# Start-up ordering between the two-part constant load and the rotary-table generator in a two-block fused transformer kernel

A Trainium2 kernel in raw Bass, reviewed for correctness before it was run.

## The reference

~~~python
import jax, jax.numpy as jnp
from jax import lax
import numpy as np
import math
D_MODEL = 2048
BATCH = 1
SEQ = 256
DEPTH = 1
PLE_DIM = 256
ATTN_HEADS = 16
ATTN_KV_HEADS = 4
ATTN_HEAD_DIM = 64
ATTN_GROUP = ATTN_HEADS // ATTN_KV_HEADS
ATTN_Q_WIDTH = ATTN_HEADS * ATTN_HEAD_DIM
ATTN_KV_WIDTH = ATTN_KV_HEADS * ATTN_HEAD_DIM
WINDOW = 128
ATTN_BLOCK = 128
ROPE_THETA = 10000.0
HGRN_WIDTH = D_MODEL // 2
HGRN_EXPAND = 128
HGRN_HEADS = HGRN_WIDTH // HGRN_EXPAND
HGRN_DK = HGRN_EXPAND
HGRN_DV = HGRN_WIDTH // HGRN_HEADS
HGRN_CHUNK = 64
D_FF = ((8 * D_MODEL + 3 * 256 - 1) // (3 * 256)) * 256
RMS_EPS = 1e-6
IN_SIZES = (ATTN_Q_WIDTH, ATTN_KV_WIDTH, ATTN_KV_WIDTH,
            HGRN_HEADS * HGRN_DK, HGRN_HEADS * HGRN_DK, HGRN_HEADS * HGRN_DV, HGRN_HEADS * HGRN_DV,
            D_MODEL, D_MODEL)
IN_WIDTH = sum(IN_SIZES)
def rms_norm(x, gain):
    xf = x.astype(jnp.float32)
    y = xf * lax.rsqrt(jnp.mean(xf * xf, axis=-1, keepdims=True) + RMS_EPS)
    return (y * gain.astype(jnp.float32)).astype(x.dtype)
def rotary(t, positions):
    half = t.shape[-1] // 2
    inv_freq = ROPE_THETA ** (-jnp.arange(half, dtype=jnp.float32) / half)
    ang = positions.astype(jnp.float32)[..., None] * inv_freq
    cos = jnp.cos(ang)[:, :, None, :]
    sin = jnp.sin(ang)[:, :, None, :]
    t1 = t[..., :half].astype(jnp.float32)
    t2 = t[..., half:].astype(jnp.float32)
    return jnp.concatenate([t1 * cos - t2 * sin, t2 * cos + t1 * sin], axis=-1).astype(t.dtype)
def sliding_window_attention(q, k, v, sinks):
    B, S, _, D = q.shape
    nb = S // ATTN_BLOCK
    qb = q.reshape(B, nb, ATTN_BLOCK, ATTN_KV_HEADS, ATTN_GROUP, D)
    def band(t):
        tp = jnp.pad(t, ((0, 0), (ATTN_BLOCK, 0), (0, 0), (0, 0)))
        tb = tp.reshape(B, nb + 1, ATTN_BLOCK, ATTN_KV_HEADS, D)
        return jnp.concatenate([tb[:, :-1], tb[:, 1:]], axis=2)
    kb, vb = band(k), band(v)
    scores = jnp.einsum('bnqhgd,bnkhd->bnhgqk', qb, kb,
                        preferred_element_type=jnp.float32) * (D ** -0.5)
    qi = jnp.arange(ATTN_BLOCK)[:, None] + ATTN_BLOCK
    ki = jnp.arange(2 * ATTN_BLOCK)[None, :]
    local = (ki <= qi) & (qi - ki < WINDOW)
    not_pad = (jnp.arange(nb) > 0)[:, None, None] | (ki >= ATTN_BLOCK)[None]
    valid = local[None] & not_pad
    scores = jnp.where(valid[None, :, None, None], scores, -jnp.inf)
    sink = jnp.broadcast_to(
        sinks.astype(jnp.float32).reshape(1, 1, ATTN_KV_HEADS, ATTN_GROUP, 1, 1),
        scores.shape[:-1] + (1,))
    probs = jax.nn.softmax(jnp.concatenate([scores, sink], axis=-1), axis=-1)[..., :-1]
    out = jnp.einsum('bnhgqk,bnkhd->bnqhgd', probs.astype(v.dtype), vb)
    return out.reshape(B, S, ATTN_HEADS * D)
def hgrn2_recurrence(q, f_logit, i, lb):
    B, S = q.shape[0], q.shape[1]
    nc = S // HGRN_CHUNK
    lb = lb.astype(jnp.float32)
    z = f_logit.astype(jnp.float32)
    log_f = jnp.log(lb + (1.0 - lb) * jax.nn.sigmoid(z))
    k = (1.0 - lb) * jax.nn.sigmoid(-z)
    qf = jax.nn.silu(q.astype(jnp.float32)) * (HGRN_DK ** -0.5)
    vf = i.astype(jnp.float32)
    def to_chunks(t):
        return t.reshape(B, nc, HGRN_CHUNK, HGRN_HEADS, t.shape[-1]).transpose(1, 0, 3, 2, 4)
    qc, kc, vc = to_chunks(qf), to_chunks(k), to_chunks(vf)
    bc = jnp.cumsum(to_chunks(log_f), axis=3)
    causal = jnp.tril(jnp.ones((HGRN_CHUNK, HGRN_CHUNK), dtype=bool))
    def step(state, inp):
        q_c, k_c, v_c, b_c = inp
        b_last = b_c[:, :, -1:, :]
        o_inter = jnp.einsum('bhtk,bhkv->bhtv', q_c * jnp.exp(b_c), state)
        diff = b_c[:, :, :, None, :] - b_c[:, :, None, :, :]
        decay = jnp.exp(jnp.where(causal[:, :, None], diff, -jnp.inf))
        scores = jnp.einsum('bhtk,bhsk,bhtsk->bhts', q_c, k_c, decay)
        o_intra = jnp.einsum('bhts,bhsv->bhtv', scores, v_c)
        new_state = (jnp.exp(b_last[:, :, 0, :])[..., None] * state
                     + jnp.einsum('bhsk,bhsv->bhkv', k_c * jnp.exp(b_last - b_c), v_c))
        return new_state, o_inter + o_intra
    state0 = jnp.zeros((B, HGRN_HEADS, HGRN_DK, HGRN_DV), jnp.float32)
    _, o = lax.scan(step, state0, (qc, kc, vc, bc))
    return o.transpose(1, 0, 3, 2, 4).reshape(B, S, HGRN_HEADS, HGRN_DV).astype(q.dtype)
def first_inputs(seed: int = 0) -> dict:
    key = jax.random.key(seed)
    ks = jax.random.split(key, 20)
    def dense(k, fan_in, fan_out):
        return jax.random.normal(k, (DEPTH, fan_in, fan_out), jnp.float32) * fan_in ** -0.5
    def gain(k, n):
        return 1.0 + 0.02 * jax.random.normal(k, (DEPTH, n), jnp.float32)
    return {
        "x": jax.random.normal(ks[0], (BATCH, SEQ, D_MODEL), jnp.float32),
        "p": jax.random.normal(ks[1], (DEPTH, BATCH, SEQ, PLE_DIM), jnp.float32),
        "positions": jnp.broadcast_to(jnp.arange(SEQ, dtype=jnp.int32), (BATCH, SEQ)),
        "g_mix_pre": gain(ks[2], D_MODEL),
        "w_in": dense(ks[3], D_MODEL, IN_WIDTH),
        "attn_sinks": jax.random.normal(ks[4], (DEPTH, ATTN_HEADS), jnp.float32),
        "hgrn_lb_logits": 0.5 * jax.random.normal(ks[5], (DEPTH + 1, HGRN_HEADS * HGRN_DK), jnp.float32),
        "hgrn_gnorm": gain(ks[6], HGRN_DV),
        "w_attn_branch": dense(ks[7], ATTN_Q_WIDTH, D_MODEL),
        "w_hgrn_branch": dense(ks[8], HGRN_HEADS * HGRN_DV, D_MODEL),
        "w_out": dense(ks[9], D_MODEL, D_MODEL),
        "g_mix_post": gain(ks[10], D_MODEL),
        "g_ffn_pre": gain(ks[11], D_MODEL),
        "w_gate_up": dense(ks[12], D_MODEL, 2 * D_FF),
        "w_down": dense(ks[13], D_FF, D_MODEL),
        "g_ffn_post": gain(ks[14], D_MODEL),
        "g_ple_pre": gain(ks[15], D_MODEL),
        "w_ple_gate": dense(ks[16], D_MODEL, D_MODEL),
        "w_ple_proj": dense(ks[17], PLE_DIM, D_MODEL),
        "g_ple_post": gain(ks[18], D_MODEL),
    }
def first_block(x, p, positions, g_mix_pre, w_in, attn_sinks, hgrn_lb_logits, hgrn_gnorm,
              w_attn_branch, w_hgrn_branch, w_out, g_mix_post, g_ffn_pre, w_gate_up, w_down,
              g_ffn_post, g_ple_pre, w_ple_gate, w_ple_proj, g_ple_post):
    B, S, _ = x.shape
    split_at = np.cumsum(IN_SIZES)[:-1].tolist()
    lb_all = jnp.cumsum(jax.nn.softmax(hgrn_lb_logits.astype(jnp.float32), axis=0), axis=0)
    for layer in range(DEPTH):
        h = rms_norm(x, g_mix_pre[layer])
        proj = h @ w_in[layer]
        aq, ak, av, hq, hf, hi, hg, gate_a, gate_b = jnp.split(proj, split_at, axis=-1)
        aq = rotary(aq.reshape(B, S, ATTN_HEADS, ATTN_HEAD_DIM), positions)
        ak = rotary(ak.reshape(B, S, ATTN_KV_HEADS, ATTN_HEAD_DIM), positions)
        av = av.reshape(B, S, ATTN_KV_HEADS, ATTN_HEAD_DIM)
        y_attn = sliding_window_attention(aq, ak, av, attn_sinks[layer])
        o = hgrn2_recurrence(hq.reshape(B, S, HGRN_HEADS, HGRN_DK),
                             hf.reshape(B, S, HGRN_HEADS, HGRN_DK),
                             hi.reshape(B, S, HGRN_HEADS, HGRN_DV),
                             lb_all[layer].reshape(HGRN_HEADS, HGRN_DK))
        o = rms_norm(o, hgrn_gnorm[layer]) * jax.nn.silu(hg.reshape(B, S, HGRN_HEADS, HGRN_DV))
        y_hgrn = o.reshape(B, S, HGRN_HEADS * HGRN_DV)
        merged = (jax.nn.sigmoid(gate_a) * (y_attn @ w_attn_branch[layer])
                  + jax.nn.sigmoid(gate_b) * (y_hgrn @ w_hgrn_branch[layer]))
        x = x + rms_norm(merged @ w_out[layer], g_mix_post[layer])
        h = rms_norm(x, g_ffn_pre[layer])
        gate, up = jnp.split(h @ w_gate_up[layer], 2, axis=-1)
        x = x + rms_norm((jax.nn.silu(gate) * up) @ w_down[layer], g_ffn_post[layer])
        ple_gate = jax.nn.sigmoid(rms_norm(x, g_ple_pre[layer]) @ w_ple_gate[layer])
        e = (p[layer].astype(x.dtype) @ w_ple_proj[layer]) * ple_gate
        x = x + rms_norm(e, g_ple_post[layer])
    return x
DEPTH_2 = 2
D_FOURIER = D_MODEL // 2
FOURIER_GROUPS = 8
FOURIER_GROUP_DIM = D_FOURIER // FOURIER_GROUPS
V_HEAD_DIM = 128
D_ATTN = D_MODEL // 2
N_HEADS = D_ATTN // V_HEAD_DIM
QK_NOPE_DIM = 128
QK_ROPE_DIM = 64
QK_HEAD_DIM = QK_NOPE_DIM + QK_ROPE_DIM
Q_LORA_RANK = D_MODEL // 4
KV_LORA_RANK = D_MODEL // 8
D_MIX = D_FOURIER + D_ATTN
IN_SPLITS = (D_FOURIER, D_FOURIER, Q_LORA_RANK, KV_LORA_RANK, QK_ROPE_DIM, D_ATTN)
D_IN = sum(IN_SPLITS)
Q_BLOCK = 128
NORM_EPS = 1e-6
DEEPNORM_ALPHA = (2 * DEPTH_2) ** 0.25
DEEPNORM_BETA = (8 * DEPTH_2) ** -0.25
def _layernorm(x, g=None, b=None):
    xf = x.astype(jnp.float32)
    mu = jnp.mean(xf, axis=-1, keepdims=True)
    var = jnp.mean(jnp.square(xf - mu), axis=-1, keepdims=True)
    y = (xf - mu) * lax.rsqrt(var + NORM_EPS)
    if g is not None:
        y = y * g.astype(jnp.float32) + b.astype(jnp.float32)
    return y.astype(x.dtype)
def _rmsnorm(x, g):
    xf = x.astype(jnp.float32)
    y = xf * lax.rsqrt(jnp.mean(jnp.square(xf), axis=-1, keepdims=True) + NORM_EPS)
    return (y * g.astype(jnp.float32)).astype(x.dtype)
def _rope_tables(positions, dtype):
    inv_freq = ROPE_THETA ** (-jnp.arange(0, QK_ROPE_DIM, 2, dtype=jnp.float32) / QK_ROPE_DIM)
    ang = positions.astype(jnp.float32)[..., None] * inv_freq
    return jnp.cos(ang).astype(dtype), jnp.sin(ang).astype(dtype)
def _apply_rope(x, cos, sin):
    x1, x2 = jnp.split(x, 2, axis=-1)
    return jnp.concatenate([x1 * cos - x2 * sin, x2 * cos + x1 * sin], axis=-1)
def _fourier_mix(u, w_fmix):
    B, S, _ = u.shape
    ug = u.reshape(B, S, FOURIER_GROUPS, FOURIER_GROUP_DIM).astype(jnp.float32)
    f = jnp.real(jnp.fft.fftn(ug, axes=(1, 3), norm="ortho")).astype(u.dtype)
    y = jnp.einsum("bsgc,gcd->bsgd", f, w_fmix)
    return y.reshape(B, S, D_FOURIER)
def _mla_attention(q_nope, q_rope, k_nope, k_rope, v):
    B, S, H, _ = q_nope.shape
    nb = S // Q_BLOCK
    scale = 1.0 / math.sqrt(QK_HEAD_DIM)
    qn = q_nope.reshape(B, nb, Q_BLOCK, H, QK_NOPE_DIM).transpose(1, 0, 2, 3, 4)
    qr = q_rope.reshape(B, nb, Q_BLOCK, H, QK_ROPE_DIM).transpose(1, 0, 2, 3, 4)
    def block(args):
        qn_b, qr_b = args
        s = (jnp.einsum("bqhd,bkhd->bhqk", qn_b, k_nope)
             + jnp.einsum("bqhr,bkr->bhqk", qr_b, k_rope)).astype(jnp.float32) * scale
        p = jax.nn.softmax(s, axis=-1).astype(v.dtype)
        return jnp.einsum("bhqk,bkhd->bqhd", p, v)
    o = lax.map(block, (qn, qr))
    return o.transpose(1, 0, 2, 3, 4).reshape(B, S, H * V_HEAD_DIM)
def second_inputs(seed: int = 0) -> dict:
    key = jax.random.key(seed)
    ks = jax.random.split(key, 16)
    f32 = jnp.float32
    x = jax.random.normal(ks[0], (BATCH, SEQ, D_MODEL), f32)
    c = jax.random.normal(ks[1], (BATCH, D_MODEL), f32)
    offs = jax.random.randint(ks[2], (BATCH, 1), 0, SEQ, dtype=jnp.int32)
    positions = (jnp.arange(SEQ, dtype=jnp.int32)[None, :] + offs).astype(jnp.int32)
    w_ada = jax.random.normal(ks[3], (DEPTH_2, D_MODEL, 3 * D_MODEL), f32) * D_MODEL ** -0.5
    b_ada = 0.02 * jax.random.normal(ks[4], (DEPTH_2, 3 * D_MODEL), f32)
    w_in = jax.random.normal(ks[5], (DEPTH_2, D_MODEL, D_IN), f32) * D_MODEL ** -0.5
    q_norm = 1.0 + 0.02 * jax.random.normal(ks[6], (DEPTH_2, Q_LORA_RANK), f32)
    w_q_b = jax.random.normal(ks[7], (DEPTH_2, Q_LORA_RANK, N_HEADS * QK_HEAD_DIM), f32) * Q_LORA_RANK ** -0.5
    kv_norm = 1.0 + 0.02 * jax.random.normal(ks[8], (DEPTH_2, KV_LORA_RANK), f32)
    w_kv_b = jax.random.normal(ks[9], (DEPTH_2, KV_LORA_RANK, N_HEADS * (QK_NOPE_DIM + V_HEAD_DIM)), f32) * KV_LORA_RANK ** -0.5
    w_fmix = jax.random.normal(ks[10], (DEPTH_2, FOURIER_GROUPS, FOURIER_GROUP_DIM, FOURIER_GROUP_DIM), f32) * FOURIER_GROUP_DIM ** -0.5
    w_out = jax.random.normal(ks[11], (DEPTH_2, D_MIX, D_MODEL), f32) * (D_MIX ** -0.5 * DEEPNORM_BETA)
    ln_g = 1.0 + 0.02 * jax.random.normal(ks[12], (DEPTH_2, D_MODEL), f32)
    ln_b = 0.02 * jax.random.normal(ks[13], (DEPTH_2, D_MODEL), f32)
    return {"x": x, "c": c, "positions": positions, "w_ada": w_ada, "b_ada": b_ada,
            "w_in": w_in, "q_norm": q_norm, "w_q_b": w_q_b, "kv_norm": kv_norm,
            "w_kv_b": w_kv_b, "w_fmix": w_fmix, "w_out": w_out, "ln_g": ln_g, "ln_b": ln_b}
def second_block(x, c, positions, w_ada, b_ada, w_in, q_norm, w_q_b, kv_norm, w_kv_b,
              w_fmix, w_out, ln_g, ln_b):
    B, S, D = x.shape
    cos, sin = _rope_tables(positions, x.dtype)
    cos_q, sin_q = cos[:, :, None, :], sin[:, :, None, :]
    c_act = jax.nn.silu(c)
    split_pts = list(np.cumsum(IN_SPLITS)[:-1])
    for l in range(DEPTH_2):
        mod = c_act @ w_ada[l] + b_ada[l]
        shift, scale, gate = jnp.split(mod, 3, axis=-1)
        h = _layernorm(x) * (1.0 + scale[:, None, :]) + shift[:, None, :]
        p = h @ w_in[l]
        u_f, z_f, cq, ckv, k_r, z_a = jnp.split(p, split_pts, axis=-1)
        y_f = _fourier_mix(u_f, w_fmix[l]) * jax.nn.silu(z_f)
        q = (_rmsnorm(cq, q_norm[l]) @ w_q_b[l]).reshape(B, S, N_HEADS, QK_HEAD_DIM)
        q_nope, q_rope = q[..., :QK_NOPE_DIM], _apply_rope(q[..., QK_NOPE_DIM:], cos_q, sin_q)
        kv = (_rmsnorm(ckv, kv_norm[l]) @ w_kv_b[l]).reshape(B, S, N_HEADS, QK_NOPE_DIM + V_HEAD_DIM)
        k_nope, v = kv[..., :QK_NOPE_DIM], kv[..., QK_NOPE_DIM:]
        k_rope = _apply_rope(k_r, cos, sin)
        y_a = _mla_attention(q_nope, q_rope, k_nope, k_rope, v) * jax.nn.silu(z_a)
        y = jnp.concatenate([y_f, y_a], axis=-1) @ w_out[l]
        x = _layernorm(DEEPNORM_ALPHA * x + gate[:, None, :] * y, ln_g[l], ln_b[l])
    return x
def setup_inputs(seed=0):
    out = dict(first_inputs(seed))
    for name, value in second_inputs(seed + 1).items():
        if name != "x":
            out[name + "_2"] = value
    return out
def reference(
    x, p, positions, g_mix_pre, w_in, attn_sinks, hgrn_lb_logits, hgrn_gnorm, w_attn_branch,
    w_hgrn_branch, w_out, g_mix_post, g_ffn_pre, w_gate_up, w_down, g_ffn_post, g_ple_pre,
    w_ple_gate, w_ple_proj, g_ple_post, c_2, positions_2, w_ada_2, b_ada_2, w_in_2, q_norm_2,
    w_q_b_2, kv_norm_2, w_kv_b_2, w_fmix_2, w_out_2, ln_g_2, ln_b_2,
):
    x = first_block(
        x, p, positions, g_mix_pre, w_in, attn_sinks, hgrn_lb_logits, hgrn_gnorm, w_attn_branch,
        w_hgrn_branch, w_out, g_mix_post, g_ffn_pre, w_gate_up, w_down, g_ffn_post, g_ple_pre,
        w_ple_gate, w_ple_proj, g_ple_post,
    )
    return second_block(
        x, c_2, positions_2, w_ada_2, b_ada_2, w_in_2, q_norm_2, w_q_b_2, kv_norm_2, w_kv_b_2,
        w_fmix_2, w_out_2, ln_g_2, ln_b_2,
    )
_drawn_inputs = setup_inputs
def setup_inputs(seed=0):
    import zlib
    import numpy as np
    out = dict(_drawn_inputs(seed))
    spreads = {}
    factors = {'attn_sinks': 3.077,
     'hgrn_gnorm': 3.795,
     'g_mix_post': 3.887,
     'g_ffn_pre': 3.934,
     'g_ffn_post': 5.387,
     'g_ple_pre': 8.0,
     'g_ple_post': 5.672,
     'b_ada_2': 8.0,
     'q_norm_2': 8.0,
     'w_q_b_2': 4.884,
     'kv_norm_2': 8.0}
    for name, (base, spread) in spreads.items():
        noise = np.random.default_rng([zlib.crc32(name.encode()), seed]).standard_normal(out[name].shape)
        drawn = base * np.exp(spread * noise) if base else spread * noise
        out[name] = __import__('jax').numpy.asarray(drawn.astype(out[name].dtype))
    for name, factor in factors.items():
        out[name] = (out[name] * factor).astype(out[name].dtype)
    return out
~~~

## The kernel before

This version read memory that it had not written, or went out of bounds:

~~~text
RuntimeError: Attempt to read data for sbuf tensor cst (id: 6) accessed memory that's uninitialized
~~~

Parts that the change does not touch are left out, as marked.

~~~python
from contextlib import ExitStack
from collections import deque
import numpy as np
import concourse.bass as bass
from concourse import mybir
F32 = mybir.dt.float32
F32R = mybir.dt.float32r
I32 = mybir.dt.int32
ALU = mybir.AluOpType
ACTF = mybir.ActivationFunctionType
AX = mybir.AxisListType
P = 128
D = 2048
DFF = 5632
NRAW = 4
NSPL = 4
LEAD = 3
SLACK = 4.5
EPS = 1e-6
MAGIC = 12582912.0
ALPHA = 4.0 ** 0.25
TWO_PI = 2.0 * np.pi
# ... lines 23 to 26 left out
LEVELS = (64, 32, 16, 8, 4, 2, 1)
K_ID, K_U, K_ONE, K_AM, K_HM = 0, 128, 256, 384, 640
K_IF = K_HM + 64 * len(LEVELS)
K_MH = K_IF + 32
K_N = K_MH + 4
# ... lines 32 to 94 left out
FPARTS = ((0, 4), (4, 8), (8, 11))
# ... lines 96 to 114 left out
def program(nc, A, out):
    es = ExitStack()
    with es:
        def sb(name, shape, dt=F32):
            return es.enter_context(nc.sbuf_tensor(name, shape, dt))
        def sem(name):
            return es.enter_context(nc.semaphore(name))
        CST = sb("cst", [P, K_N])
        COLS = sb("cols", [P, 80])
        BCOL = sb("bcol", [P, 96])
        MOD = sb("mod", [P, 96])
        ROPE = sb("rope", [P, 2, 2, 2, 32])
        ST = sb("st", [P, 256])
        RAW = sb("raw", [P, NRAW, 1024])
        WH = sb("wh", [P, NSPL, 1024], F32R)
        WL = sb("wl", [P, NSPL, 1024], F32R)
        HH = sb("hh", [P, 16, 256], F32R)
        HL = sb("hl", [P, 16, 256], F32R)
        AH = sb("ah", [P, 16, 256], F32R)
        AL = sb("al", [P, 16, 256], F32R)
        AR = sb("arena", [P, 88 * 256])
        BANK = [es.enter_context(nc.psum_tensor(f"bank{i}", [P, 512], F32)) for i in range(8)]
# ... lines 137 to 183 left out
        IDN = CST[:, K_ID:K_ID + P]
        ONES = CST[:, K_ONE:K_ONE + P]
# ... lines 186 to 314 left out
        CS_ = [kb(o, 3)[:, 0:2 * 258].rearrange("p (k n) -> p k n", k=2) for o in (61, 48)]
        CC_ = [kb(o, 1) for o in (60, 52)]
        WF_ = [kb(o, 4).rearrange("p (g n) -> p g n", g=8) for o in (56, 53)]
        AB = kb(80, 8).rearrange("p (s g n) -> p s g n", s=2, g=8)
        def prefetch(l, rel, tk):
            q = "pool"
            CS, CC, WF = CS_[l], CC_[l], WF_[l]
# ... lines 322 to 353 left out
        H, Y = Split(HH, HL), Split(AH, AL)
        ALL = list(range(16))
# ... lines 356 to 358 left out
        STG = kb(2, 1)[0:16, 0:128]
        t_stg = dma("sp", STG, A["g_mix_pre"].rearrange("a (r c) -> (a r) c", c=P), "stg", [])
        t_x = [[dma("sp", X0[:, :, c:c + 256], xd[:, :, c:c + 256], f"x0{c}", []) for c in (0, 256)]]
        STK, STB = kb(0, 1)[:, 0:128], kb(0, 1)[:, 128:256]
# ... lines 363 to 370 left out
        NSTK = at
        t_stk = dma("pool", STB[0:96, :], A["b_ada_2"].rearrange("a (r c) -> (a r) c", c=P), "stk", [])
        POSI, POSF = kb(1, 1)[0:4, 0:128].bitcast(I32), kb(1, 1)[0:4, 128:256]
# ... lines 374 to 379 left out
        POS = ST[:, 248:252]
        LBR = kb(32, 8).rearrange("p (a n) -> p a n", a=2)
        SINK = ST[:, 232:248]
        GN = ST[:, 96:224]
# ... lines 384 to 390 left out
        WORK = {}
# ... lines 392 to 431 left out
        ADA = [kb(80, 4), kb(84, 4)]
# ... lines 433 to 505 left out
        CCOL = COLS[:, 48:64]
# ... lines 507 to 594 left out
                    held_out[0] = False
                    between()
                at_once(g)
                flush()
            elif evac is not None:
                (sides if name == "pproj" else chain).append(evac(acc, t, done, *args))
        def tr_split(nat, toks, dst, kts, scale=None, bias=None, tmp=None, tmp_rel=None, res=None, late=0.0):
            if not isinstance(toks, list):
                toks = [toks]
            parts = []
            for k0 in range(0, len(kts), 2):
                kk = kts[k0:k0 + 2]
                if not parts:
                    (bk,) = yield from banks(1, toks, late=late)
                elif free:
                    (bk,) = yield from banks(1)
                else:
                    for z in parts:
                        put_split(*z)
                    parts = []
                    (bk,) = yield from banks(1)
                b = BANK[bk]
                for q in range(len(kk)):
                    for m in range(2):
                        f = q == 0 and m == 0
                        t = tr(b[:, q * 256 + m * P:q * 256 + (m + 1) * P],
                               nat[:, m, (k0 + q) * P:(k0 + q + 1) * P],
                               toks if f else None, bank_rel[bk] if f else None,
                               sig=(q == len(kk) - 1 and m == 1))
                if res is not None:
                    res["pe"] = t
                parts.append((bk, t, dst, kk, k0, scale, bias, tmp, tmp_rel))
            yield
            for z in parts:
                put_split(*z)
            yield
        def put_split(bk, t, dst, kk, k0, scale, bias, tmp, tmp_rel):
            wr = [dst.read[k] for k in kk]
            n = len(kk)
            assert kk == list(range(kk[0], kk[0] + n))
            hi, lo = dst.hi[:, kk[0]:kk[0] + n, :], dst.lo[:, kk[0]:kk[0] + n, :]
            ps = BANK[bk][:, 0:n * 256].rearrange("p (k t) -> p k t", k=n)
            if bias is not None:
                T = tmp[(k0 // 2) % 2]
                r = tmp_rel.get((k0 // 2) % 2)
                for q in range(n):
                    o = T[:, q * 256:(q + 1) * 256]
                    if q:
                        ta = act(o, ps[:, q, :], ACTF.Identity, t, r, scale=scale[k0 + q], bias=bias[k0 + q])
                    else:
                        tv = ts(o, ps[:, q, :], scale[k0 + q], bias[k0 + q], ALU.mult, ALU.add, t, r)
                give(bk, [ta, tv])
                T = T.rearrange("p (k t) -> p k t", k=2)[:, 0:n, :]
                th = act(hi, T, ACTF.Copy, ta, tv, wr)
                tl = tt(lo, T, hi.bitcast(F32), ALU.subtract, th, wr)
                tmp_rel[(k0 // 2) % 2] = tl
            elif scale is not None:
                for q in range(n):
                    th = act(hi[:, q, :], ps[:, q, :], ACTF.Copy, t, wr, scale=scale[k0 + q])
                for q in range(n):
                    tl = stt(lo[:, q, :], ps[:, q, :], scale[k0 + q], hi[:, q, :].bitcast(F32),
                             ALU.mult, ALU.subtract, th)
                give(bk, tl)
            else:
                th = act(hi, ps, ACTF.Copy, t, wr)
                tl = tt(lo, ps, hi.bitcast(F32), ALU.subtract, th)
                give(bk, tl)
            for k in kk:
                dst.tok[k] = tl
                dst.high[k] = th
        def tr_half(nat, toks, dst, kts, m, scale, bias=None, tmp=None, tmp_rel=None, res=None):
            n = len(kts)
            (bk,) = yield from banks(1, toks)
            for q in range(n):
                t = tr(BANK[bk][:, q * P:(q + 1) * P], nat[:, q * P:(q + 1) * P], toks if q == 0 else None,
                       bank_rel[bk] if q == 0 else None, sig=(q == n - 1))
            if res is not None:
                res["pe"] = t
            yield
            while any(dst.lent[k // 4] for k in kts):
                yield
            wr = [dst.read[k] for k in kts]
            hi = dst.hi[:, kts[0]:kts[0] + n, m * P:(m + 1) * P]
            lo = dst.lo[:, kts[0]:kts[0] + n, m * P:(m + 1) * P]
            ps = BANK[bk][:, 0:n * P].rearrange("p (k t) -> p k t", k=n)
            if bias is None:
                for q in range(n):
                    th = act(hi[:, q, :], ps[:, q, :], ACTF.Copy, t, wr, scale=scale[q])
                for q in range(n):
                    tl = stt(lo[:, q, :], ps[:, q, :], scale[q], hi[:, q, :].bitcast(F32), ALU.mult, ALU.subtract, th)
                give(bk, tl)
            else:
                T = tmp.rearrange("p (k t) -> p k t", k=n)
                tm = []
                for q in range(n):
                    if q < 2:
                        t1 = act(T[:, q, :], ps[:, q, :], ACTF.Identity, t, tmp_rel.get(id(tmp)), scale=scale[q],
                                 bias=bias[q])
                    else:
                        t2 = ts(T[:, q, :], ps[:, q, :], scale[q], bias[q], ALU.mult, ALU.add, t1,
                                tmp_rel.get(id(tmp)))
                tm = [t1, t2]
                give(bk, t2)
                th = act(hi, T, ACTF.Copy, tm, wr)
                tl = tt(lo, T, hi.bitcast(F32), ALU.subtract, th, wr)
                tmp_rel[id(tmp)] = tl
            dst.put(kts, m, tl)
            yield
        BNS = ST[:, 96:144].rearrange("p (m c s) -> p m c s", m=2, c=4)
        def bn_stats(m, c, src, *w):
            return put("dve", lambda e: e.bn_stats(BNS[:, m, c, :], src[:, m, c * 512:(c + 1) * 512]), w,
                       cost=0.6)
        def rstd_of(ss, n, *w):
            m = ss.shape[1]
            s, r = stat(m), stat(m)
            t = red(s, ss, ALU.add, *w)
            t = ts(s, s, 1.0 / n, EPS, ALU.mult, ALU.add, t)
            t = tt(r, s, CST[:, K_MH:K_MH + m], ALU.pow, t, eng="pool")
            return r, t
        JUNK = kb(58, 2)
        junk = {"a": None}
        def square_sum(src, accum, *w):
            n = src.shape[-1]
            o = JUNK[:, 0:n]
            junk["a"] = act(o, src, ACTF.Square, *w, junk["a"], accum=accum)
            return junk["a"]
        t_id = t_cst
        def cols_gen():
            tp = cp(POSF, POSI, t_pos)
            yield from next_unit()
            bk = free.popleft()
            tr(BANK[bk][:, 0:NSTK], STK[0:NSTK, :], t_stk, t_id, bank_rel[bk], idn=CST[0:NSTK, K_ID:K_ID + NSTK])
            tr(BANK[bk][:, 128:224], STB[0:96, :], idn=CST[0:96, K_ID:K_ID + 96])
            t = tr(BANK[bk][:, 256:260], POSF, tp, idn=CST[0:4, K_ID:K_ID + 4], sig=True)
            t1 = cp(COLS[:, 0:NSTK], BANK[bk][:, 0:NSTK], t)
            cp(BCOL[:, :], BANK[bk][:, 128:224], t)
            t2 = cp(POS, BANK[bk][:, 256:260], t)
            give(bk, t2)
            t_ccol[0] = act(CCOL, CCOL, ACTF.Silu, t1)
            first["cols"] = t2
        def cols_of(name, l=0):
            o = col[name, l]
            return [COLS[:, o + i:o + i + 1] for i in range(min(16, NSTK - o))]
        GM = ST[:, 0:16]
        bk = free.popleft()
        t = tr(BANK[bk][:, 0:16], STG, t_stg, t_id, idn=CST[0:16, K_ID:K_ID + 16], sig=True)
        t_gm = cp(GM, BANK[bk][:, 0:16], t)
        give(bk, t_gm)
        st_at[0] = 16
        x_rd = []
        force[0] = True
        def x_part(c, k0=0, k1=4):
            kts = list(range(4 * c + k0, 4 * c + k1))
            res = {}
            force[0] = True
            for _ in tr_split(X0[:, :, kts[0] * P:(kts[-1] + 1) * P], [t_x[c] if c else t_x[0][k0 // 2], t_gm], H, kts,
                              scale=[GM[:, k:k + 1] for k in kts], res=res):
                pass
            force[0] = False
            if c == 3:
                x_rd.append(res["pe"])
        def x_load(c):
            cs = slice(c * 512, (c + 1) * 512)
            t_x.append(dma("sp", X0[:, :, cs], xd[:, :, cs], f"x{c}", []))
        x_part(0, 0, 2)
        take_item()
        x_part(0, 2, 4)
        x_load(1)
        take_item()
        late_tok = {}
        def hook2():
            x_load(3)
            late_tok["cst2"] = dma("act", CST[:, K_U:K_N], A["k_cst"][:, K_U:K_N], "cst2", [t_x[2]])
            dma("pool", SINK, A["attn_sinks"].partition_broadcast(P).rearrange("p a n -> p (a n)"), "lb", [t_x[3]])
            late_tok["gn"] = dma("pool", GN, A["hgrn_gnorm"].partition_broadcast(P).rearrange("p a n -> p (a n)"),
                                 "lb", [t_x[3]])
        HOOKS = {0: lambda: x_part(1), 1: lambda: x_load(2), 2: hook2, 3: lambda: x_part(2), 5: lambda: x_part(3)}
        SS = ST[:, 224:232].rearrange("p (m c) -> p m c", m=2)
        R1 = COLS[:, 76:78]
        NR1 = COLS[:, 78:80]
        first = {}
        t_rope = {}
        qk_tok = {}
        hg_tok = {}
        def next_unit():
            g = gu[0]
            while gu[0] == g and not force[0]:
                yield
        def x_stats():
            for c in range(4):
                yield from next_unit()
                for m in range(2):
                    t = square_sum(X0[:, m, c * 512:(c + 1) * 512], SS[:, m, c:c + 1], t_x[c])
            x_rd.append(t)
            r, t = rstd_of(SS, D, t, late_tok["cst2"])
            t = cp(R1, r, t, t_gm)
            first["r1"] = t
            first["nr1"] = ts(NR1, R1, -1.0, None, ALU.mult, None, t)
        def tables():
            yield from cols_gen()
            t = first["cols"]
            yield
            RW = kb(14, 2)
            for s in range(2):
                ang = RW[:, 0:64].rearrange("p (m n) -> p m n", m=2)
                kk_ = RW[:, 64:128]
                rr = RW[:, 128:192]
                for m in range(2):
                    t = ts(ang[:, m, :], CST[:, K_IF:K_IF + 32], POS[:, 2 * s + m:2 * s + m + 1], None, ALU.mult,
                           None, t)
                for q in range(2):
                    a2 = RW[:, 0:64]
                    t = ts(kk_, a2, 1.0 / TWO_PI, 0.25 * q, ALU.mult, ALU.add, t)
                    t = ts(kk_, kk_, MAGIC, None, ALU.add, None, t)
                    t = ts(kk_, kk_, -MAGIC, None, ALU.add, None, t)
                    yield
                    t = stt(rr, kk_, -C1, a2, ALU.mult, ALU.add, t)
                    t = stt(rr, kk_, -C2, rr, ALU.mult, ALU.add, t)
                    t = stt(rr, kk_, -C3, rr, ALU.mult, ALU.add, t)
                    yield
                    if q:
                        t = ts(rr, rr, float(np.pi / 2), None, ALU.add, None, t)
                    t = ts(rr, rr, PI32, -PI32, ALU.min, ALU.max, t)
                    t = act(ROPE[:, s, q, :, :].rearrange("p m n -> p (m n)"), rr, ACTF.Sin, t)
                    yield
            first["rope"] = t
        chain.append(x_stats())
        sides.append(tables())
        def rope(nat, heads, ta, tb, outv, s, toks, rel):
            t_o = None
            while "rope" not in first:
                yield
            for m in range(2):
                v = nat[:, m, :].rearrange("p (h z n) -> p h z n", z=2, n=32)
                a = ta[:, m, :].rearrange("p (h z n) -> p h z n", z=2, n=32)
                b = tb[:, m, :].rearrange("p (h z n) -> p h z n", z=2, n=32)
                sn = ROPE[:, s, 0, m, :].unsqueeze(1).to_broadcast([P, heads, 32])
                cs2 = ROPE[:, s, 1, m, :].unsqueeze(1).to_broadcast([P, heads * 2, 32])
                t1 = tt(a.rearrange("p h z n -> p (h z) n"), v.rearrange("p h z n -> p (h z) n"), cs2, ALU.mult,
                        toks, rel, first["rope"])
                t2 = tt(b[:, :, 0, :], v[:, :, 1, :], sn, ALU.mult, toks, rel)
                t3 = tt(b[:, :, 1, :], v[:, :, 0, :], sn, ALU.mult)
                yield
                for o4, a4, b4, op in outv(m)(a, b):
                    t_o = tt(o4, a4, b4, op, t3)
                yield
            rope.tok = t_o
        AQT = kb(56, 8).rearrange("p (b s t) -> p b s t", b=2, s=4)
        AKT = kb(64, 2).rearrange("p (b t) -> p b t", b=2)
        AV = kb(66, 2).rearrange("p (m n) -> p m n", m=2)
        TA = kb(40, 4).rearrange("p (m n) -> p m n", m=2)
        TB = kb(44, 4).rearrange("p (m n) -> p m n", m=2)
        TC = kb(68, 4).rearrange("p (m n) -> p m n", m=2)
        tfree = {"A": [], "B": [], "C": []}
        def ev_q(acc, tok, done, b):
            for m in range(2):
                t = act(TA[:, m, :], acc[m][:, :], ACTF.Copy, tok, first["r1"], tfree["A"], scale=R1[:, m:m + 1])
            done(t)
            yield
            def outv(m):
                def f(a, bb):
                    o = TA[:, m, :].rearrange("p (g k z n) -> p k g z n", g=4, k=2, z=2)
                    a5 = a.rearrange("p (k g) z n -> p k g z n", k=2)
                    b5 = bb.rearrange("p (k g) z n -> p k g z n", k=2)
                    return [(o[:, :, :, z, :], a5[:, :, :, z, :], b5[:, :, :, z, :], op)
                            for z, op in ((0, ALU.subtract), (1, ALU.add))]
                return f
            yield from rope(TA, 8, TB, TC, outv, 0, [t], tfree["B"] + tfree["C"])
            t_o = rope.tok
            tfree["B"] = tfree["C"] = [t_o]
            for s0 in (0, 2):
                (bk,) = yield from banks(1, t_o)
                for q in range(2):
                    for m in range(2):
                        f = q == 0 and m == 0
                        t = tr(BANK[bk][:, q * 256 + m * P:q * 256 + (m + 1) * P],
                               TA[:, m, (s0 + q) * P:(s0 + q + 1) * P], t_o if f else None,
                               bank_rel[bk] if f else None, sig=(q == 1 and m == 1))
                yield
                t2 = cp(AQT[:, b, s0:s0 + 2, :].rearrange("p s t -> p (s t)"), BANK[bk][:, :], t, x_rd, eng="act")
                give(bk, t2)
                qk_tok["q", b] = t2
                tfree["A"] = [t, t2]
        def ev_kv(acc, tok, done):
            for m in range(2):
                act(TA[:, m, 0:256], acc[m][:, 0:256], ACTF.Copy, tok, first["r1"], tfree["A"], scale=R1[:, m:m + 1])
                t = act(AV[:, m, :], acc[m][:, 256:512], ACTF.Copy, scale=R1[:, m:m + 1])
            qk_tok["v"] = t
            done(t)
            yield
            def outv(m):
                def f(a, bb):
                    o = TA[:, m, 0:256].rearrange("p (h z n) -> p h z n", z=2, n=32)
                    return [(o[:, :, z, :], a[:, :, z, :], bb[:, :, z, :], op)
                            for z, op in ((0, ALU.subtract), (1, ALU.add))]
                return f
            yield from rope(TA[:, :, 0:256], 4, TB[:, :, 0:256], TC[:, :, 0:256], outv, 0, [t],
                            tfree["B"] + tfree["C"])
            t_o = rope.tok
            tfree["B"] = tfree["C"] = [t_o]
            (bk,) = yield from banks(1, t_o)
            for q in range(2):
                for m in range(2):
                    f = q == 0 and m == 0
                    t = tr(BANK[bk][:, q * 256 + m * P:q * 256 + (m + 1) * P],
                           TA[:, m, q * P:(q + 1) * P], t_o if f else None,
                           bank_rel[bk] if f else None, sig=(q == 1 and m == 1))
            yield
            t2 = cp(AKT.rearrange("p b t -> p (b t)"), BANK[bk][:, :], t, eng="act")
            give(bk, t2)
            qk_tok["k"] = t2
            tfree["A"] = [t, t2]
        block("qkv", H, ALL, ev_q, 0, whole="hxw", ahead=1, hooks=HOOKS)
        block("qkv", H, ALL, ev_q, 1)
        block("qkv", H, list(range(16)), ev_kv)
        ON = kb(48, 8).rearrange("p (m n) -> p m n", m=2)
        on_tok = {}
        def attention(half):
            S = kb(72 + 8 * half, 4).rearrange("p (h k) -> p h k", h=4)
            PT = kb(76 + 8 * half, 4)
            s_rel, pt_rel = x_rd, x_rd
            yield
            for kvb in range(2):
                while ("v" not in qk_tok) or ("k" not in qk_tok):
                    yield
                h0 = 4 * (2 * kvb + half)
                r0 = 64 * half
                for n in range(2):
                    nk = 256 if n else 128
                    k0 = 0
                    moff = K_AM if n else K_AM + P
                    nb = 2 if n else 1
                    per = 4 // nb
                    bks = yield from banks(nb, qk_tok["q", kvb], qk_tok["k"])
                    for g in range(4):
                        bk = bks[g // per]
                        o = BANK[bk][:, (g % per) * nk:(g % per + 1) * nk]
                        t = mm(o, AQT[r0:r0 + 64, kvb, g, n * P:(n + 1) * P], AKT[r0:r0 + 64, kvb, 0:nk],
                               True, True, [qk_tok["q", kvb], qk_tok["k"]], bank_rel[bk], sig=(g % per == per - 1))
                        if g % per == per - 1:
                            tb = t
                    yield
                    mask = CST[:, moff:moff + nk].unsqueeze(1).to_broadcast([P, per, nk])
                    for i, bk in enumerate(bks):
                        t = stt(S[:, i * per:(i + 1) * per, 0:nk],
                                BANK[bk][:, :].rearrange("p (h k) -> p h k", h=per), 0.125, mask,
                                ALU.mult, ALU.add, tb, s_rel)
                        give(bk, t)
                    mx, nm, e1, sm, rs = stat(4), stat(4), stat(4), stat(4), stat(4)
                    t = red(mx, S[:, :, 0:nk], ALU.max, t)
                    t = tt(mx, mx, SINK[:, h0:h0 + 4], ALU.max, t, late_tok["gn"])
                    t = ts(nm, mx, -1.0, None, ALU.mult, None, t)
                    t_d = tt(e1, SINK[:, h0:h0 + 4], nm, ALU.add, t)
                    yield
                    for g in range(4):
                        t = act(S[:, g, 0:nk], S[:, g, 0:nk], ACTF.Exp, t_d, bias=nm[:, g:g + 1],
                                accum=sm[:, g:g + 1])
                    t2 = act(e1, e1, ACTF.Exp, t_d)
                    yield
                    t_s = tt(sm, sm, e1, ALU.add, t2)
                    t_s = put("dve", lambda e, rs=rs, sm=sm: e.reciprocal(rs, sm), [t_s])
                    nkt = nk // P
                    bks = yield from banks(nb, t2)
                    for g in range(4):
                        bk = bks[g // per]
                        for kt in range(nkt):
                            c0 = ((g % per) * nkt + kt) * P
                            tp = tr(BANK[bk][:, c0:c0 + P], S[:, g, kt * P:(kt + 1) * P], t2, bank_rel[bk],
                                    sig=(g % per == per - 1 and kt == nkt - 1))
                    s_rel = tp
                    yield
                    for i, bk in enumerate(bks):
                        t = cp(PT[:, i * 512:(i + 1) * 512], BANK[bk][:, :], tp, pt_rel,
                               eng="act" if i == 0 else "dve")
                        give(bk, t)
                        if i == 0:
                            t_p0 = t
                    yield
                    (bk,) = yield from banks(1, t, t_p0)
                    for g in range(4):
                        for kt in range(nkt):
                            c0 = (g * nkt + kt) * P
                            tp = mm(BANK[bk][:, g * 64:(g + 1) * 64], PT[:, c0:c0 + P],
                                    AV[:, kt, 64 * (2 * kvb + half):64 * (2 * kvb + half) + 64],
                                    kt == 0, kt == nkt - 1, [t, t_p0, qk_tok["v"]], bank_rel[bk],
                                    sig=(g == 3 and kt == nkt - 1))
                    pt_rel = tp
                    yield
                    t = tt(ON[:, n, h0 * 64:(h0 + 4) * 64].rearrange("p (g d) -> p g d", g=4),
                           BANK[bk][:, 0:256].rearrange("p (g d) -> p g d", g=4),
                           rs.unsqueeze(2).to_broadcast([P, 4, 64]), ALU.mult, tp, t_s)
                    give(bk, t)
                    yield
                    on_tok[kvb, half, n] = t
                    if half == 1 and n == 1:
                        while (kvb, 0, 1) not in on_tok:
                            yield
                        res = {}
                        yield from tr_split(ON[:, :, kvb * 512:(kvb + 1) * 512],
                                            [on_tok[kvb, h, m] for h in range(2) for m in range(2)], Y,
                                            list(range(4 * kvb, 4 * kvb + 4)), res=res)
# ... lines 996 to 998 left out
        QT = kb(0, 8).rearrange("p (h t) -> p h t", h=8)
        KT = kb(8, 8).rearrange("p (h t) -> p h t", h=8)
        BT = kb(16, 8).rearrange("p (h t) -> p h t", h=8)
        V = kb(24, 8).rearrange("p (m n) -> p m n", m=2)
        HG = kb(32, 8).rearrange("p (m n) -> p m n", m=2)
# ... lines 1004 to 1038 left out
        def ev_hf(acc, tok, done, b):
            cs = slice(b * 512, (b + 1) * 512)
            for m in range(2):
                act(TA[:, m, :], acc[m][:, :], ACTF.Sigmoid, tok, first["r1"], first["rope"], tfree["A"], scale=R1[:, m:m + 1])
                t = act(TB[:, m, :], acc[m][:, :], ACTF.Sigmoid, tok, first["nr1"], tfree["B"], scale=NR1[:, m:m + 1])
            done(t)
            yield
# ... lines 1046 to 1073 left out
        def ev_hq(acc, tok, done, b):
            for m in range(2):
                t = act(TA[:, m, :], acc[m][:, :], ACTF.Silu, tok, first["r1"], first["rope"], tfree["A"], scale=R1[:, m:m + 1])
            done(t)
            yield
# ... lines 1079 to 1100 left out
        def hgrn(b):
            E = kb(64 + 4 * b, 4)
            S = kb(72 + 4 * b, 4).rearrange("p (h m t) -> p h m t", h=4, m=2)
            X = kb(80 + 2 * b, 2).rearrange("p (h t) -> p h t", h=4)
# ... lines 1105 to 1184 left out
            O = E.rearrange("p (m n) -> p m n", m=2)
# ... lines 1186 to 1197 left out
            SQ = S.rearrange("p h m t -> p (h m t)")
# ... lines 1199 to 1206 left out
            for m in range(2):
                o = O[:, m, :].rearrange("p (h n) -> p h n", h=4)
                t = tt(o, o, r[:, 4 * m:4 * m + 4].unsqueeze(2).to_broadcast([P, 4, P]), ALU.mult, t1)
                t = tt(o, o, GN.unsqueeze(1).to_broadcast([P, 4, P]), ALU.mult, t, late_tok["gn"])
                t = tt(O[:, m, :], O[:, m, :], HG[:, m, b * 512:(b + 1) * 512], ALU.mult, t, hg_tok["g", b])
                yield
# ... lines 1213 to 1215 left out
        GA = kb(40, 16).rearrange("p (m n) -> p m n", m=2)
        gb_place = [kb(56, 4), kb(60, 4), kb(0, 4), kb(4, 4)]
        GB = [z.rearrange("p (m n) -> p m n", m=2) for z in gb_place]
# ... lines 1219 to 1230 left out
        XR = kb(64, 16).rearrange("p (m n) -> p m n", m=2)
        ph3 = now()
        t_x2 = []
        GR = kb(32, 8)
# ... lines 1235 to 1274 left out
        YR = kb(16, 16).rearrange("p (m n) -> p m n", m=2)
# ... lines 1276 to 1342 left out
        G_ = [kb(0, 4).rearrange("p (m n) -> p m n", m=2), kb(4, 4).rearrange("p (m n) -> p m n", m=2)]
        U_ = [kb(8, 4).rearrange("p (m n) -> p m n", m=2), kb(12, 4).rearrange("p (m n) -> p m n", m=2)]
        E_ = kb(40, 16).rearrange("p (m n) -> p m n", m=2)
# ... lines 1346 to 1399 left out
        for part, (p0, p1) in enumerate(FPARTS):
# ... lines 1401 to 1405 left out
            if part == 2:
                PN = kb(56, 2).rearrange("p (m n) -> p m n", m=2)
# ... lines 1408 to 1430 left out
        def ev_pg(acc, tok, done, n):
# ... lines 1432 to 1434 left out
            G = G_[n % 2]
# ... lines 1436 to 1450 left out
        MV = ST[:, 192:196].rearrange("p (m s) -> p m s", m=2)
        VE = ST[:, 196:198]
        TT2 = [kb(8, 2), kb(10, 2)]
        SUMS = ST[:, 204:220].rearrange("p (m s c) -> p m s c", m=2, s=2)
        def ln_half(m, LR, *t):
            ME, V = MV[:, m, :], VE[:, m:m + 1]
# ... lines 1457 to 1470 left out
        TX = [kb(0, 4).rearrange("p (m n) -> p m n", m=2), kb(4, 4).rearrange("p (m n) -> p m n", m=2)]
        LR, NM = ST[:, 198:200], ST[:, 200:202]
# ... lines 1473 to 1507 left out
        def ev_pg_last(acc, tok, done, m):
# ... lines 1509 to 1511 left out
            G = G_[1]
# ... lines 1513 to 1539 left out
        def layer(l, tk):
            x_tok, t_mod = [], []
            CS = CS_[l]
# ... lines 1543 to 1546 left out
            FY = kb(12, 8).rearrange("p (m n) -> p m n", m=2)
            CU = [kb(37, 2), kb(39, 2)]
# ... lines 1549 to 1587 left out
            QN = kb(29, 8).rearrange("p (h t) -> p h t", h=8)
            QR = kb(20, 4).rearrange("p (h t) -> p h t", h=4)
            KR = [kb(24, 1), kb(11, 1)]
            VN = kb(54, 8).rearrange("p (m n) -> p m n", m=2)
            ZT = kb(80, 4).rearrange("p (m n) -> p m n", m=2)
            TQ = kb(0, 4).rearrange("p (m n) -> p m n", m=2)
            TR_ = kb(4, 4).rearrange("p (m n) -> p m n", m=2)
            TS = kb(8, 4).rearrange("p (m n) -> p m n", m=2)
            KN = kb(45, 8).rearrange("p (h t) -> p h t", h=8)
            fr = {"q": None, "r": None}
            SQ2 = ST[:, 156:158].unsqueeze(2)
            RQ, RK = ST[:, 160:162], ST[:, 162:164]
            VQ = ST[:, 164:166]
# ... lines 1601 to 1642 left out
            TK = kb(6, 2).rearrange("p (m n) -> p m n", m=2)
            TP = kb(86, 2).rearrange("p (m n) -> p m n", m=2)
# ... lines 1645 to 1714 left out
            YA = kb(37, 8).rearrange("p (m n) -> p m n", m=2)
            SCL = float(192 ** -0.5)
            def mla(half):
                PB = kb(25 + 2 * half, 2).rearrange("p (h k) -> p h k", h=2)
                PT = kb(62, 2) if half else kb(84, 2)
# ... lines 1720 to 1827 left out
            GW, LG, LB = kb(0, 8), kb(32, 8), kb(40, 8)
            Z = kb(16, 16).rearrange("p (m n) -> p m n", m=2)
            DG = kb(8, 1)[0:16, 0:128]
# ... lines 1831 to 1867 left out
            def ev_o_last(acc, tok, done, m):
# ... lines 1869 to 1876 left out
                LR = ST[:, 202 + m:203 + m]
# ... lines 1878 to 1905 left out
_INS = ["x", "p", "positions", "g_mix_pre", "w_in", "attn_sinks", "hgrn_lb_logits", "hgrn_gnorm",
# ... lines 1907 to 1910 left out
def kernel(**inputs):
# ... lines 1912 to 1917 left out
    for name, a in data.items():
        arrays[f"in_{name}"] = a
        aps[name] = nc.dram_tensor(f"in_{name}", a.shape, mybir.dt.from_np(a.dtype), kind="ExternalInput").ap()
    aps["lb_row"] = nc.dram_tensor("lb_row", (2, 1024), F32, kind="Internal").ap()
    aps["g_row"] = nc.dram_tensor("g_row", (2, 2048), F32, kind="Internal").ap()
    o = nc.dram_tensor("out_0", (1, 256, 2048), F32, kind="ExternalOutput").ap()
# ... lines 1924 to 1926 left out
~~~

## The change

The constant tensor `CST` arrives in two pieces, so that the identity needed for the first transposes comes early and everything from `K_U` on comes later, behind the third slice of x. The rotary-table generator needs the inverse frequencies at `K_IF`, which are in the later piece. The change holds that generator until the later load has been issued, then passes its completion token together with the token of the transposed position columns to the first multiply. The rest of the pipeline keeps its order and its buffers.

~~~diff
--- before.py
+++ after.py
@@ -791,9 +791,11 @@
             first["r1"] = t
             first["nr1"] = ts(NR1, R1, -1.0, None, ALU.mult, None, t)
         def tables():
             yield from cols_gen()
-            t = first["cols"]
+            while "cst2" not in late_tok:
+                yield
+            t = [first["cols"], late_tok["cst2"]]
             yield
             RW = kb(14, 2)
             for s in range(2):
                 ang = RW[:, 0:64].rearrange("p (m n) -> p m n", m=2)
~~~

## The check

The check is the build for the chip, then a run in the instruction-level simulator with its race detector on. The run must end, and the outputs must be finite and agree with the reference within bounds. The ways it can end:

A. it passes
B. a data race: two accesses to the same memory (SBUF, PSUM or DRAM) that nothing orders, a PSUM bank conflict among them
C. a semaphore race: a wait that different increments can meet, or an increment or clear that is not ordered with a wait and can change what the wait sees
D. deadlock or hang: instructions wait on each other for ever, whether the build finds the cycle, the simulator stops, or the run times out
E. NaN or inf turns up in an output or on the way
F. wrong values: finite, but they differ from the reference by more than the check allows
G. a read of memory that was never written or still holds another tile's data, or an access out of bounds
H. the build refuses the kernel: no space, an operand or instruction that the hardware rules do not allow, or a check of the builder such as low-precision accumulation
I. the chip stops the program with an error

## The review, before the run

**The fault being repaired.** `K_IF` is 640 + 64·7 = 1088, so `CST[:, K_IF:K_IF + 32]` lies in `K_U:K_N` (128 to 1124). Only `late_tok["cst2"] = dma("act", CST[:, K_U:K_N], ...)` in `hook2` writes that range, and it waits on `t_x[2]`. The old first multiply waited only on `first["cols"]`, whose work starts after one unit. That read could easily precede the load, which matches the reported uninitialised read of `cst`.

**The new wait.** The first `ts(ang[:, m, :], CST[...], ...)` receives `t = [first["cols"], late_tok["cst2"]]`. Lists already go through these wait arguments, for example `toks` in `rope` and `wr` in `put_split`. After m=0, `t` is a single token. The m=1 read and the s=1 reads follow on the same engine, after the wait was met. One wait therefore covers all four reads.

**Hang while building.** `while "cst2" not in late_tok: yield` ends when `HOOKS[2]` runs inside the first qkv block. `cols_gen` has already returned its bank with `give(bk, t2)`, so no bank is held across the new yields. `x_part` drains its own generator and needs only a free bank. The consumer in `rope` spins on `"rope" not in first` by the same idiom, after `done(t)` has released its accumulators.

**Hang while running.** The token exists before the vector instruction that waits on it is emitted. The load waits on `t_x[2]`, issued at hook 1, also earlier. Every edge points backward in emission order, so no cycle forms. The vector queue may stall for some microseconds, which costs only time.

**Direct lookups.** `ev_hf` and `ev_hq` use `first["rope"]` without a loop. They follow the qkv evacuations, which spin on rope. The tables move by about one or two units, so a missing key is unlikely.

**Other readers of the late constants.**
- `x_stats` passes `late_tok["cst2"]` to `rstd_of`. The Pool `pow` reading `K_MH` waits on a vector token that follows that wait.
- The attention masks at `K_AM` are read on the vector engine after scores. Those scores depend on `qk_tok["q", kvb]`, hence on rope and on the new wait.
- The hgrn reads of `K_U` and `K_HM` should come after the `first["rope"]` waits. That code is not shown in full.
- The early transposes use only `K_ID` columns 0 to 127, under `t_cst`. They do not overlap the late write.

**Scratch and state.** `RW = kb(14, 2)` overlaps `KT = kb(8, 8)`, but the hf and hq evacuations wait on `first["rope"]`, so a later table phase stays ordered. `ROPE` is read only behind `first["rope"]`. `POS` is `ST[:, 248:252]`, beside `SINK` at 232:248 and `SS` at 224:232, with no overlap.

**Semaphores.** `cst2` appears with a single load here, so its wait is unambiguous. SINK and GN share `lb`, and only the later token is used, which covers both. The skill's DMA page warns that an intermediate count on a shared semaphore does not identify which load landed. An earlier `lb` load in the omitted lines with its own wait would be suspect; none is visible.

**Numerics.** The argument reduction and the clamp to ±`PI32` before `Sin` are unchanged.

**Least trust.** An early reader of the late constants in omitted code, such as `ONES` in the modulation work, would repeat the old failure. The modulation looks like weight-by-column products that need no ones matrix. The previous run also stopped early, so later phases are not vouched for by it.

Chances: A 0.65, B 0.06, C 0.07, D 0.04, E 0.02, F 0.05, G 0.08, H 0.02, I 0.01.

Forecast: A.

## The result

The version failed with a data race.

~~~text
PsumBankConflict: PSUM bank conflict (core 0): Activation READ(bank6) and the earlier DVE READ(bank6) both use PSUM bank 6, partitions 0-31, and nothing orders them: the earlier instruction is DVE instruction #1243 and engine Activation is only synchronized with DVE instructions through #1241. Two engines may not access one 2048-byte PSUM bank within the same 32-partition quadrant at the same time, reads included and whether or not their bytes overlap (here partitions 0-127 on DVE and 0-127 on Activation): the bank is one single-ported RAM per partition and the hardware does not arbitrate. On trn2 the NEFF runs to completion and NRT reports TRAINIUM_NC_ERROR_TYPE_PSUM_COLLISION (NRT_EXEC_COMPLETED_WITH_ERR, code 1004), a colliding read can return corrupted data and a colliding Activation or DVE write is mostly dropped; measured for every pairing of a PE write, an Activation read or write and a DVE read or write in one block, clean across quadrants and across banks. Order the two with a semaphore wait, or put them on different banks. (neuron-cc's scheduler fences such pairs, in a pass concourse does not run; Tile serializes the accesses to each PSUM bank.)
Prior Instruction I-8160 : DVE TensorScalarPtr wait:S[s_pe]>=698 out=[dt.float32@arena_set+2048:[[22528, 128], [1, 256]]] in=[dt.float32@bank6_set:[[512, 128], [1, 256]], dt.float32@mod_set+16:[[96, 128], [1, 1]], dt.float32@mod_set:[[96, 128], [1, 1]]] op0=AluOpType.mult reverse0=False op1=AluOpType.add reverse1=False apply_transpose=False is_tensor_scalar_addr=False is_scalar_tensor_tensor=False is_tensor_tensor_scan=False negate_second_output=False  update:S[s_dve]++1
Current Instruction I-4113 : ACT Activation wait:S[s_pe]>=698 out=[dt.float32@arena_set+2304:[[22528, 128], [1, 256]]] in=[dt.float32@bank6_set+256:[[512, 128], [1, 256]], dt.float32@mod_set+1:[[96, 128], [1, 1]], dt.float32@mod_set+17:[[96, 128], [1, 1]], 0] func=ActivationFunctionType.Identity  update:S[s_act]++1
~~~

## The repair

A later version passed the same check. Against the failing version:

~~~diff
--- before.py
+++ after.py
@@ -596,18 +596,23 @@
                     between()
                 at_once(g)
                 flush()
             elif evac is not None:
                 (sides if name == "pproj" else chain).append(evac(acc, t, done, *args))
         def tr_split(nat, toks, dst, kts, scale=None, bias=None, tmp=None, tmp_rel=None, res=None, late=0.0):
             if not isinstance(toks, list):
                 toks = [toks]
             parts = []
+            if bias is not None:
+                yield from ready(*toks)
+                if len(free) == 4:
+                    yield from tr_affine(nat, toks, dst, kts, scale, bias, tmp, tmp_rel, res)
+                    return
             for k0 in range(0, len(kts), 2):
                 kk = kts[k0:k0 + 2]
                 if not parts:
                     (bk,) = yield from banks(1, toks, late=late)
                 elif free:
                     (bk,) = yield from banks(1)
                 else:
                     for z in parts:
                         put_split(*z)
@@ -622,36 +627,66 @@
                                toks if f else None, bank_rel[bk] if f else None,
                                sig=(q == len(kk) - 1 and m == 1))
                 if res is not None:
                     res["pe"] = t
                 parts.append((bk, t, dst, kk, k0, scale, bias, tmp, tmp_rel))
             yield
             for z in parts:
                 put_split(*z)
             yield
+        def tr_affine(nat, toks, dst, kts, scale, bias, tmp, tmp_rel, res):
+            bks = [free.popleft() for _ in range(4)]
+            tp = []
+            for q, bk in enumerate(bks):
+                for m in range(2):
+                    t = tr(BANK[bk][:, m * P:(m + 1) * P], nat[:, m, q * P:(q + 1) * P],
+                           toks if q == 0 and m == 0 else None, bank_rel[bk] if m == 0 else None, sig=(m == 1))
+                tp.append(t)
+            res["pe"] = t
+            yield
+            for p in range(2):
+                T = tmp[p]
+                r = tmp_rel.get(p)
+                i = 2 * p
+                tv = ts(T[:, 0:256], BANK[bks[i]][:, 0:256], scale[i], bias[i], ALU.mult, ALU.add, tp[i], r)
+                ta = act(T[:, 256:512], BANK[bks[i + 1]][:, 0:256], ACTF.Identity, tp[i + 1], r, scale=scale[i + 1],
+                         bias=bias[i + 1])
+                give(bks[i], tv)
+                give(bks[i + 1], ta)
+                kk = kts[2 * p:2 * p + 2]
+                T = T.rearrange("p (k t) -> p k t", k=2)
+                wr = [dst.read[k] for k in kk]
+                hi, lo = dst.hi[:, kk[0]:kk[0] + 2, :], dst.lo[:, kk[0]:kk[0] + 2, :]
+                th = act(hi, T, ACTF.Copy, ta, tv, wr)
+                tl = tt(lo, T, hi.bitcast(F32), ALU.subtract, th, wr)
+                tmp_rel[p] = tl
+                for k in kk:
+                    dst.tok[k] = tl
+                    dst.high[k] = th
+            yield
         def put_split(bk, t, dst, kk, k0, scale, bias, tmp, tmp_rel):
             wr = [dst.read[k] for k in kk]
             n = len(kk)
             assert kk == list(range(kk[0], kk[0] + n))
             hi, lo = dst.hi[:, kk[0]:kk[0] + n, :], dst.lo[:, kk[0]:kk[0] + n, :]
             ps = BANK[bk][:, 0:n * 256].rearrange("p (k t) -> p k t", k=n)
             if bias is not None:
                 T = tmp[(k0 // 2) % 2]
                 r = tmp_rel.get((k0 // 2) % 2)
                 for q in range(n):
                     o = T[:, q * 256:(q + 1) * 256]
-                    if q:
-                        ta = act(o, ps[:, q, :], ACTF.Identity, t, r, scale=scale[k0 + q], bias=bias[k0 + q])
+                    if (k0 // 2) % 2:
+                        t = act(o, ps[:, q, :], ACTF.Identity, t, r, scale=scale[k0 + q], bias=bias[k0 + q])
                     else:
-                        tv = ts(o, ps[:, q, :], scale[k0 + q], bias[k0 + q], ALU.mult, ALU.add, t, r)
-                give(bk, [ta, tv])
+                        t = ts(o, ps[:, q, :], scale[k0 + q], bias[k0 + q], ALU.mult, ALU.add, t, r)
+                give(bk, t)
                 T = T.rearrange("p (k t) -> p k t", k=2)[:, 0:n, :]
-                th = act(hi, T, ACTF.Copy, ta, tv, wr)
+                th = act(hi, T, ACTF.Copy, t, wr)
                 tl = tt(lo, T, hi.bitcast(F32), ALU.subtract, th, wr)
                 tmp_rel[(k0 // 2) % 2] = tl
             elif scale is not None:
                 for q in range(n):
                     th = act(hi[:, q, :], ps[:, q, :], ACTF.Copy, t, wr, scale=scale[k0 + q])
                 for q in range(n):
                     tl = stt(lo[:, q, :], ps[:, q, :], scale[k0 + q], hi[:, q, :].bitcast(F32),
                              ALU.mult, ALU.subtract, th)
                 give(bk, tl)
~~~

## Which parts matter

Each of these was run through the same check:

- only the part of the repair at lines 631 to 631 (from `def put_split(bk, t, dst, kk, k0, scale, bias, tmp, tmp_rel):`) of the failing version: failed with a data race, as before
- only the part of the repair at lines 642 to 648 (from `if q:`) of the failing version: passed the check

## Why

**The fault.** It lies in the bias branch of `put_split`, which the change did not touch. One bank holds two transposed slices, and the branch gives one to each engine:

- `tv = ts(o, ps[:, q, :], scale[k0 + q], bias[k0 + q], ALU.mult, ALU.add, t, r)` for q = 0, on the vector engine;
- `ta = act(o, ps[:, q, :], ACTF.Identity, t, r, scale=scale[k0 + q], bias=bias[k0 + q])` for q = 1, on the scalar engine.

Both wait on the same `t`, the token of the last transpose, and on the same `r`. Neither waits on the other. `give(bk, [ta, tv])` orders only the next user of the bank.

**How the message arises.** Both printed instructions carry `wait:S[s_pe]>=698`. The vector one reads bank 6 from element 0, the scalar one from element 256, 256 elements each on all 128 partitions. The bytes are disjoint, but 512 fp32 values are one 2 KiB bank.

The vector output starts at arena element 2048, which is 8·256 and matches `kb(8, 2)`, the first tile of `TT2`. The scalar output at 2304 is that tile's second half. Its operands at `mod_set` +1 and +17 are one column past the vector instruction's +0 and +16. The two are therefore q = 0 and q = 1 of one pass through this loop. The scalar engine had seen the vector engine only through #1241, and the conflicting read is #1243.

**Why it appeared now.** The previous version has the same branch, but its run ended at the uninitialised read of `cst`. With the added wait the run got past that point and reached the modulated transposes. The change exposed the race and did not make it.

**What removes it.** The part at lines 642 to 648 passed alone. It picks the engine by `(k0 // 2) % 2`, so both slices of a bank go to one engine. It also chains `t`, so the second read waits for the first. The closing `give(bk, t)` and `th = act(hi, T, ACTF.Copy, t, wr)` stay correct with one token, because the last `t` follows the earlier one. This is a cure: no two engines read the bank within that loop any more.

**What is not needed.** The part that inserts `tr_affine` before `put_split` failed as before when run alone. By itself it adds a function that nothing calls.

The opening hunk of `tr_split` sends a case with four free banks to that function. There each bank holds one slice and is read by one engine, which also avoids this conflict and keeps both engines at work. It applies only when `len(free) == 4`; other cases still reach `put_split`.

**Not settled.** The opening hunk together with `tr_affine`, without the rewrite of `put_split`, was not run. The runs also do not show how many later calls of the old branch would have conflicted, because the simulator stopped at this one.

## On a chip

Yes, whenever the two reads overlap, which nothing prevents, since both are released by the same PE count. The Trainium skill's page "PSUM — Partial Sum Buffer" reports that a ScalarE read with a VectorE read on one bank and quadrant raised the collision error on every execute of its test, for disjoint columns of the bank as well as for the same bytes. It adds that colliding readers mostly got wrong data, while the run completes with status 1004.

## The review in hindsight

The review followed the constant load and the new wait soundly, and the run did get past the old failure. It missed the race because it stayed close to the changed lines.

It wrote "The previous run also stopped early, so later phases are not vouched for by it." That was the right premise, but the sentence only hedged. No later PSUM evacuation was then read for two engines in one bank, and B received 0.06. The place named for least trust was a possible early use of `ONES`.

The review had even cited `put_split`, but only for "`wr` in `put_split`" as proof that wait arguments accept lists. The bias branch of that function is printed. `ps` is a single `BANK[bk]`, the loop sends q = 0 to `ts` and q = 1 to `act`, and both take `t, r`.

The neighbours show the contrast. The scale branch makes `tl` wait on `th`. The bias branch of `tr_half`, with the same mix of engines, passes `t1` to its `ts`. Listing the readers of each bank and the token between them would have found this branch, which has no such token.

## What to carry to other kernels

When a change repairs a failure that stopped a run early, the code after that point is untested by that run, so review it as if it were new. For each PSUM bank, list every engine that reads or writes it between its acquisition and its release, and find the wait that orders each pair on different engines. Two engines' reads of disjoint columns still conflict when they overlap in time and share a 32-partition quadrant, and a shared wait on the producer orders neither reader against the other. For example, keep one bank's readers on one engine, or pass the first reader's token to the second.
